# Attention reordered to run all heads on the first query half before the second, with per-half head tiles, a unified output-projection job list and an earlier first-half norm

A Trainium2 kernel in Tile, reviewed for correctness before it was run.

## The reference

~~~python
import jax, jax.numpy as jnp
from jax import lax
import numpy as np
D_MODEL = 1024
BATCH = 1
SEQ = 1024
DEPTH = 1
CHUNK = 64
N_META = 16
D_MIX = D_MODEL
D_ATTN = D_MIX // 2
HEAD_DIM = 64
N_HEADS = D_ATTN // HEAD_DIM
D_POOL = D_MIX - D_ATTN
POOL_WINDOWS = (2, 4, 8, 16)
N_POOL_GROUPS = len(POOL_WINDOWS)
POOL_GROUP_DIM = D_POOL // N_POOL_GROUPS
D_IN = 3 * D_ATTN + N_HEADS + D_POOL
D_FF = ((8 * D_MODEL + 3 * 256 - 1) // (3 * 256)) * 256
Q_BLOCK = 128
EPS = 1e-6
kernel_name = "hymba_fox_poolformer_block"
def _rmsnorm(x, w):
    x32 = x.astype(jnp.float32)
    y = x32 * lax.rsqrt(jnp.mean(x32 * x32, axis=-1, keepdims=True) + EPS)
    return (y * w.astype(jnp.float32)).astype(x.dtype)
def _forgetting_attention(q, k, v, cum_logf):
    L = q.shape[2]
    scale = HEAD_DIM ** -0.5
    outs = []
    for q0 in range(0, L, Q_BLOCK):
        q1 = min(q0 + Q_BLOCK, L)
        qb = q[:, :, q0:q1]
        kp = k[:, :, :q1]
        vp = v[:, :, :q1]
        s = jnp.einsum("bhqd,bhkd->bhqk", qb, kp).astype(jnp.float32) * scale
        s = s + (cum_logf[:, :, q0:q1, None] - cum_logf[:, :, None, :q1])
        t_idx = jnp.arange(q0, q1)[:, None]
        s_idx = jnp.arange(q1)[None, :]
        s = jnp.where(s_idx <= t_idx, s, -jnp.inf)
        p = jax.nn.softmax(s, axis=-1).astype(v.dtype)
        outs.append(jnp.einsum("bhqk,bhkd->bhqd", p, vp))
    return jnp.concatenate(outs, axis=2)
def _trailing_mean_minus_self(u, window):
    L = u.shape[1]
    cs = jnp.concatenate([jnp.zeros_like(u[:, :1]), jnp.cumsum(u, axis=1)], axis=1)
    t = jnp.arange(L)
    lo = jnp.maximum(t + 1 - window, 0)
    total = cs[:, 1:] - cs[:, lo]
    count = (t + 1 - lo).astype(jnp.float32)[None, :, None]
    return total / count - u
def _layer(h, norm1_w, w_in, b_fgate, q_norm_w, k_norm_w, w_pool, pool_scale,
           w_out, norm2_w, w_gate, w_up, w_down):
    B, L, _ = h.shape
    n1 = _rmsnorm(h, norm1_w)
    proj = n1 @ w_in.astype(h.dtype)
    q, k, v, fg, u = jnp.split(
        proj, [D_ATTN, 2 * D_ATTN, 3 * D_ATTN, 3 * D_ATTN + N_HEADS], axis=-1)
    q = _rmsnorm(q.reshape(B, L, N_HEADS, HEAD_DIM), q_norm_w).transpose(0, 2, 1, 3)
    k = _rmsnorm(k.reshape(B, L, N_HEADS, HEAD_DIM), k_norm_w).transpose(0, 2, 1, 3)
    v = v.reshape(B, L, N_HEADS, HEAD_DIM).transpose(0, 2, 1, 3)
    log_f = jax.nn.log_sigmoid((fg + b_fgate.astype(fg.dtype)).astype(jnp.float32))
    cum_logf = jnp.cumsum(log_f.transpose(0, 2, 1), axis=-1)
    a_out = _forgetting_attention(q, k, v, cum_logf)
    a_out = a_out.transpose(0, 2, 1, 3).reshape(B, L, D_ATTN)
    u32 = u.astype(jnp.float32)
    pooled = jnp.stack(
        [_trailing_mean_minus_self(u32[..., g * POOL_GROUP_DIM:(g + 1) * POOL_GROUP_DIM], w)
         for g, w in enumerate(POOL_WINDOWS)], axis=2).astype(h.dtype)
    p_out = jnp.einsum("blgc,gcd->blgd", pooled, w_pool.astype(h.dtype)).reshape(B, L, D_POOL)
    p_out = p_out * pool_scale.astype(h.dtype)
    mix = jnp.concatenate([a_out, p_out], axis=-1) @ w_out.astype(h.dtype)
    h = h + mix
    n2 = _rmsnorm(h, norm2_w)
    ffn = (jax.nn.silu(n2 @ w_gate.astype(h.dtype)) * (n2 @ w_up.astype(h.dtype))) @ w_down.astype(h.dtype)
    return h + ffn
def setup_inputs(seed: int = 0) -> dict:
    key = jax.random.key(seed)
    ks = jax.random.split(key, 16)
    x = jax.random.normal(ks[0], (BATCH, SEQ, D_MODEL), jnp.float32)
    meta_tokens = jax.random.normal(ks[1], (N_META, D_MODEL), jnp.float32)
    norm1_w = 1.0 + 0.05 * jax.random.normal(ks[2], (DEPTH, D_MODEL), jnp.float32)
    w_in = jax.random.normal(ks[3], (DEPTH, D_MODEL, D_IN), jnp.float32) * D_MODEL ** -0.5
    w_in = w_in.at[:, :, 3 * D_ATTN:3 * D_ATTN + N_HEADS].multiply(0.1)
    b_fgate = 2.0 + 2.0 * jax.random.uniform(ks[4], (DEPTH, N_HEADS), jnp.float32)
    q_norm_w = 1.0 + 0.05 * jax.random.normal(ks[5], (DEPTH, HEAD_DIM), jnp.float32)
    k_norm_w = 1.0 + 0.05 * jax.random.normal(ks[6], (DEPTH, HEAD_DIM), jnp.float32)
    w_pool = jax.random.normal(ks[7], (DEPTH, N_POOL_GROUPS, POOL_GROUP_DIM, POOL_GROUP_DIM),
                               jnp.float32) * POOL_GROUP_DIM ** -0.5
    pool_scale = 1.0 + 0.1 * jax.random.normal(ks[8], (DEPTH, D_POOL), jnp.float32)
    w_out = jax.random.normal(ks[9], (DEPTH, D_MIX, D_MODEL), jnp.float32) * D_MIX ** -0.5
    norm2_w = 1.0 + 0.05 * jax.random.normal(ks[10], (DEPTH, D_MODEL), jnp.float32)
    w_gate = jax.random.normal(ks[11], (DEPTH, D_MODEL, D_FF), jnp.float32) * D_MODEL ** -0.5
    w_up = jax.random.normal(ks[12], (DEPTH, D_MODEL, D_FF), jnp.float32) * D_MODEL ** -0.5
    w_down = jax.random.normal(ks[13], (DEPTH, D_FF, D_MODEL), jnp.float32) * D_FF ** -0.5
    return {"x": x, "meta_tokens": meta_tokens, "norm1_w": norm1_w, "w_in": w_in,
            "b_fgate": b_fgate, "q_norm_w": q_norm_w, "k_norm_w": k_norm_w,
            "w_pool": w_pool, "pool_scale": pool_scale, "w_out": w_out,
            "norm2_w": norm2_w, "w_gate": w_gate, "w_up": w_up, "w_down": w_down}
def reference(x, meta_tokens, norm1_w, w_in, b_fgate, q_norm_w, k_norm_w, w_pool,
              pool_scale, w_out, norm2_w, w_gate, w_up, w_down):
    B = x.shape[0]
    meta = jnp.broadcast_to(meta_tokens.astype(x.dtype)[None], (B, N_META, D_MODEL))
    h = jnp.concatenate([meta, x], axis=1)
    for layer in range(DEPTH):
        h = _layer(h, norm1_w[layer], w_in[layer], b_fgate[layer], q_norm_w[layer],
                   k_norm_w[layer], w_pool[layer], pool_scale[layer], w_out[layer],
                   norm2_w[layer], w_gate[layer], w_up[layer], w_down[layer])
    return h[:, N_META:]
_drawn_inputs = setup_inputs
def setup_inputs(seed=0):
    import zlib
    import numpy as np
    out = dict(_drawn_inputs(seed))
    spreads = {}
    factors = {'q_norm_w': 6.835, 'k_norm_w': 6.639}
    for name, (base, spread) in spreads.items():
        noise = np.random.default_rng([zlib.crc32(name.encode()), seed]).standard_normal(out[name].shape)
        drawn = base * np.exp(spread * noise) if base else spread * noise
        out[name] = __import__('jax').numpy.asarray(drawn.astype(out[name].dtype))
    for name, factor in factors.items():
        out[name] = (out[name] * factor).astype(out[name].dtype)
    return out
~~~

## The kernel before

This version passed the check below.

Parts that the change does not touch are left out, as marked.

~~~python
from contextlib import ExitStack
import concourse.bass as bass
import concourse.tile as tile
from concourse import mybir
from concourse._compat import with_exitstack
FT = mybir.dt.float32
FR = mybir.dt.float32r
AF = mybir.ActivationFunctionType
OP = mybir.AluOpType
AX = mybir.AxisListType
D = 1024
KT = D // 128
META = 16
SEQ = 1024
L = META + SEQ
NH = 8
HD = 64
NP = NH // 2
FF = 2816
NF = FF // 128
ST = 9
EPS = 1e-6
BIG = 1e30
CH3 = ((0, 348), (348, 346), (694, 346))
CHQ = ((16, 512), (528, 512))
PRE = 1
VC, VK = 640, 6
SQ = 4
RA, LW = 10, 4
NB = (3, 6)
CW, KW, SW, W1 = 2, 2, 3, 3
TL = 3
HL, LL, LS = 8, 5, 2
LA = 3
MAXN = [(2, 0, 0), (0, 2, 2, 2, 2, 2, 2)] * 6 + [(2, 2, 2), (2, 2, 2), (0, 1, 1, 1, 1, 0, 0), (0,) * 7]
SUBV = 4
MID = 1
VST = 3
AGE = 2
RAMP = 1
FILL = [11 / 37] * 8 + [.75] * 6 + [2] * 2
CJ, XW = {1: (0, 1), 2: (2, 3), 3: (4, 5), 4: (6, 7)}, 3
@with_exitstack
def block_kernel(ctx, tc, hT, n1w, w_f, w_v, w_u, w_qk, b_f, qnw, knw, w_pool, pscale, w_out, n2w, w_g, w_up, w_d, outT):
    nc = tc.nc
    U = ctx.enter_context(tc.tile_pool(name="U", bufs=1))
    DR = ctx.enter_context(tc.tile_pool(name="DR", bufs=1, space=bass.MemoryType.DRAM))
    PSP = ctx.enter_context(tc.tile_pool(name="PSP", bufs=8, space=bass.MemoryType.PSUM))
    ctx.enter_context(tc.manual_schedule())
    NU, NHS, NAUX = 41, 10, 3
# ... lines 51 to 54 left out
    def ut(cols, dt=FT, s="u"):
        return U.tile([128, cols], dt, tag="u", bufs=NU, padded_shape=None, name=nm(s))
    def hs(cols, dt=FT, s="h"):
        return U.tile([128, cols], dt, tag="hs", bufs=NHS, name=nm(s))
    def ps(s="ps"):
        return PSP.tile([128, 512], FT, tag="ps", name=nm(s))
    def const(shape, dt, s):
        return U.tile(shape, dt, name=s, bufs=1)
# ... lines 63 to 65 left out
    V, A, G = nc.vector, nc.scalar, nc.gpsimd
# ... lines 67 to 103 left out
    psc = const([128, 4], FT, "psc")
    bfg = const([128, NH], FT, "bfg")
    nc.sync.dma_start(n1, n1w)
    def split_w(stage, cols, mk, he, le):
        h, l = mk(cols, FR, "wh"), mk(cols, FR, "wl")
        if he is A:
            A.activation(h, stage, AF.Copy)
        else:
            he.tensor_copy(h, stage)
# ... lines 113 to 118 left out
    def aux(cols, dt=FT, s="ax"):
        return U.tile([128, cols], dt, tag="aux", bufs=NAUX, name=nm(s))
# ... lines 121 to 152 left out
    for k in range(KT):
# ... lines 154 to 179 left out
        W = slice(128 * k, 128 * k + 128)
# ... lines 181 to 205 left out
    vst, vsd = [], DR.tile([ST, 128, 192 * NH], FT, name="vsd")
    rcol = const([128, ST], FT, "rcol")
    def v_mm(j):
        sz = min(128, L - 128 * j)
        T = slice(128 * j, 128 * j + sz)
        p = ps("v")
        for k in range(KT):
            vh, vl = wv[k // 2]
            W = slice(512 * (k % 2), 512 * (k % 2) + 512)
# ... lines 215 to 252 left out
    qkd = {c: DR.tile([NP, 2, 128, L], FT, name=f"{c}d") for c in "qk"}
# ... lines 254 to 301 left out
    KAT = []
    def gates():
# ... lines 304 to 343 left out
        for j in range(ST):
            sz = min(128, L - 128 * j)
            if j % 4 == 0:
                pk = ps("kt")
            o = 128 * (j % 4)
            nc.tensor.transpose(pk.bitcast(FR)[:32, o:o + sz], kaf[:sz, 32 * j:32 * j + 32], ident[:sz, :sz])
            if j % 4 == 3 or j == ST - 1:
                A.activation(KAT[0][:32, 512 * (j // 4):512 * (j // 4) + o + sz], pk[:32, :o + sz], AF.Copy)
        yield
    order = [("q", 0)] + [(c, i) for i in range(1, NP - 1) for c in "kq"]
    order += [("u", g) for g in (3, 2, 1, 0)] + [("k", NP - 1), ("q", NP - 1)]
    staged = []
    def load_w(x):
        c, i = order[x]
        return load((w_u[i] if c == "u" else w_qk[2 * i + (c == "k")]).rearrange("p k f -> p (k f)"), 1024, aux)
    gt = gates()
    for j in range(4, ST):
# ... lines 361 to 375 left out
        if j == 7:
            staged.append(load_w(1))
            wcur = split_w(staged.pop(0), 1024, ut, A, V)
    def proj_mm(w, o, n):
        wh, wl = w
        p = ps("pj")
        for k in range(KT):
            W = slice(128 * k, 128 * k + 128)
# ... lines 384 to 388 left out
    def pool(g, u):
        src = u
        for i in range(g + 1):
            w = 1 << i
            lo = 2 * w - 1
            dst = ut(L, FT, "uw")
            G.tensor_tensor(dst[:, lo:], src[:, lo:], src[:, lo - w:L - w], op=OP.add)
            src = dst
        pooled[g] = u[:, META:]
        def last():
            V.scalar_tensor_tensor(pooled[g], src[:, META:], 1.0 / (2 << g), pooled[g], op0=OP.mult, op1=OP.subtract)
        late_u.append(last)
    mixp = [None] * 4
    def pool_map(g):
        ph, pl = psplit[g]
        h, l = ut(SEQ, FR, "mph"), ut(SEQ, FR, "mpl")
        W = slice(128 * g, 128 * g + 128)
        for b in range(2):
            S = slice(512 * b, 512 * b + 512)
            p = ps("pm")
            mm(p, wph[:, W], ph[:, S], start=True, stop=False)
            mm(p, wpl[:, W], ph[:, S], start=False, stop=False)
            mm(p, wph[:, W], pl[:, S], start=False, stop=True)
            A.activation(h[:, S], p, AF.Copy, scale=psc[:, g:g + 1])
            V.scalar_tensor_tensor(l[:, S], p, psc[:, g:g + 1], f(h)[:, S], op0=OP.mult, op1=OP.subtract)
        mixp[g] = (h, l)
    h2 = [None] * KT
    mixa = []
    def out_mm(mix, w, half):
        p = ps("o")
        S = slice(512 * half, 512 * half + 512)
        n = len(mix)
        for k in reversed(range(n)):
            h, l = mix[k]
            W = slice(128 * k, 128 * k + 128)
            mm(p, w[0][:, W], h[:, S], start=k == n - 1, stop=False)
            mm(p, w[1][:, W], h[:, S], start=False, stop=False)
            mm(p, w[0][:, W], l[:, S], start=False, stop=k == 0)
        return p
    fill_q = []
    split_done = []
    jobs = []
    def out_load(x):
        mix_of, ks, m, first = jobs[x]
        n = 128 * sum(k1 - k0 for k0, k1 in ks)
        s, o = (hs if n <= 512 else aux)(n, FT, "wos"), 0
        for k0, k1 in ks:
            nc.sync.dma_start(s[:, o:o + 128 * (k1 - k0)], w_out[m, :, k0:k1, :].rearrange("p k f -> p (k f)"))
            o += 128 * (k1 - k0)
        return s
    def h_load(x):
        if x < len(jobs) and jobs[x][3] and h2[jobs[x][2]] is None:
            h2[jobs[x][2]] = ut(SEQ, FT, "h2")
            nc.sync.dma_start(h2[jobs[x][2]], hT[:, jobs[x][2], META:])
    def out_split(s):
        n = s.shape[1]
        if n > 512:
            return split_w(s, n, aux, A, G)
        t = aux(2 * n, FR, "wo")
        h, l = t[:, :n], t[:, n:]
        A.activation(h, s, AF.Copy)
        G.tensor_tensor(l, s, f(h), op=OP.subtract)
        return h, l
    wo = {}
    post = []
    def flush():
        while post:
            post.pop(0)()
    def fill(n):
        while n and fill_q and fill_q[0][0] <= len(split_done):
            flush()
            fill_q.pop(0)[1]()
            n -= 1
    def out_job(x, b, p=None):
        mix_of, ks, m, first = jobs[x]
        if b == 0:
            if x not in wo:
                wo[x] = out_split(out_load(x))
            for y in (x + 1, x + 2):
                if y < len(jobs) and y not in wo:
                    wo[y] = out_load(y)
            h_load(x)
            h_load(x + 1)
        p = out_mm(mix_of(), wo[x], b) if p is None else p
        S = slice(512 * b, 512 * b + 512)
        post.append(lambda: V.tensor_tensor(h2[m][:, S], p, h2[m][:, S], op=OP.add))
        if b == 1:
            wo.pop(x)
        elif x + 1 < len(jobs):
            wo[x + 1] = out_split(wo[x + 1])
    def out_fill(need, mix_of, ks, ms, first):
        for m in ms:
            x = len(jobs)
            jobs.append((mix_of, ks, m, first))
            fill_q.extend([(need, lambda x=x: out_job(x, 0)), (need, lambda x=x: out_job(x, 1))])
    vhb = []
    Mc = [const([128, 4, 68], FR, f"Mc{i}") for i in range(2)]
    for t in Mc:
        G.memset(f(t), 0.0)
        V.tensor_copy(t[:, :, 64:66], onesf[:, 0:8].rearrange("p (a e) -> p a e", e=2))
    heads = {}
    def stack(h):
        dma = nc.sync.dma_start
        T, B = slice(0, 64), slice(64, 128)
        R = (T, B)[h % 2]
        Q1, Q2, K1, K2 = heads[h] = ut(SEQ, FR, "Q1"), ut(SEQ, FR, "Q2"), ut(L, FR, "K1"), ut(L, FR, "K2")
        q, k = [[qkd[c][h // 2, a, R, :n] for a in range(2)] for c, n in (("q", SEQ), ("k", L))]
        for t, P, src in ((Q1, T, q[0]), (K1, T, k[0]), (Q1, B, q[0]), (K1, B, k[1]), (Q2, T, q[1]), (K2, T, k[0])):
            dma(f(t)[P], src)
        dma(f(Q2)[64:66], f(KAT[0])[4 * h + 2:4 * h + 4, :SEQ])
        dma(f(K2)[64:68], f(KAT[0])[4 * h:4 * h + 4])
    def vload(h):
        if h < 2:
            vhb.append([ut(192 * nj, FR, "vh").rearrange("p (j c) -> p j c", c=192) for nj in (5, 4)])
        for t, j, n, sz in ((0, 0, 5, 128), (1, 5, 3, 128), (1, 8, 1, 16)):
            o = j - 5 * t
            nc.sync.dma_start(f(vhb[h % 2][t])[:sz, o:o + n], vsd[j:j + n, :sz, 192 * h:192 * h + 192].rearrange("j p c -> p j c"))
    bg = []
    def background(n):
        while n and bg:
            bg.pop(0)()
            n -= 1
    mparts = {}
    def mx_steps(h, b):
        Q1, Q2, K1, K2 = heads[h]
        mp = U.tile([128, 4, 3], FT, tag="mp", bufs=3, name=nm("mp"))
        mparts[h, b] = mp
        V.memset(mp, -3e38)
        steps = []
        for a in range(4):
            i = 4 * b + a
            T = slice(128 * i, 128 * i + 128)
            Ls = META + 128 * (i + 1)
            nch = -(-Ls // 512)
            sizes = {1: [Ls], 2: [Ls // 2] * 2, 3: [348, 346, 346]}[nch]
            o = 0
            for c, n in enumerate(sizes):
                def step(T=T, o=o, n=n, a=a, c=c, last=c == nch - 1):
                    p = ps("s")
                    mm(p[:, :n], Q1[:, T], K1[:, o:o + n], start=True, stop=False)
                    if last:
                        mm(p[:, n - 128:n], ident, maskB, start=False, stop=False)
                    mm(p[:, :n], Q2[0:66, T], K2[0:66, o:o + n], start=False, stop=True)
                    V.tensor_reduce(mp[:, a, c:c + 1], p[:, :n], op=OP.max, axis=AX.X)
                steps.append(step)
                o += n
        return steps
    mcount = [0]
    def mt(h, b):
        Q2 = heads[h][1]
        mc = Mc[mcount[0] % 2]
        mcount[0] += 1
        mx = U.tile([128, 4], FT, tag="mx", bufs=3, name=nm("mx"))
        V.tensor_reduce(mx, mparts[h, b], op=OP.max, axis=AX.X)
        V.tensor_scalar(mc[:, :, 66:67], mx[:, :, None], -1.0, None, op0=OP.mult)
        V.scalar_tensor_tensor(mc[:, :, 67:68], mx[:, :, None], -1.0, f(mc)[:, :, 66:67], op0=OP.mult, op1=OP.subtract)
        def fin():
            p = ps("mt")
            for a in range(4):
                nc.tensor.transpose(p.bitcast(FR)[:68, 128 * a:128 * a + 128], mc[:, a, :], ident)
            A.activation(Q2[64:68, 512 * b:512 * b + 512], p[64:68], AF.Copy)
        return fin
    a32 = {}
    def sp_steps(h, b):
        Q1, Q2, K1, K2 = heads[h]
        vb = vhb[h % 2]
        last_j = 4 if b == 0 else ST - 1
        state = {}
        def cols_of(j):
            lo = 128 * j - META - 512 * b
            return lo, max(lo, 0)
        def front(js, g):
            p = ps("st")
            p32, ph = ut(512, FT, "p32"), hs(512, FR, "ph")
            g["p32"], g["ph"], g["parts"] = p32, ph, []
            o = 0
            for j in js:
                sz = min(128, L - 128 * j)
                lo, c0 = cols_of(j)
                n = 512 - c0
                T, F = slice(128 * j, 128 * j + sz), slice(512 * b + c0, 512 * b + 512)
                x0 = c0 - lo
                nx = min(n, 128 - x0)
                mm(p[:sz, o:o + n], K1[:, T], Q1[:, F], start=True, stop=False)
                if nx > 0:
                    mm(p[:sz, o:o + nx], ident[:sz, :sz], maskA[:sz, x0:x0 + nx], start=False, stop=False)
                mm(p[:sz, o:o + n], K2[:68, T], Q2[:68, F], start=False, stop=True)
                if g["parts"] and g["parts"][-1][0] == sz:
                    g["parts"][-1][2] = o + n
                else:
# ... lines 579 to 588 left out
        def back(js, g):
            if js[0] == 0:
                state["pv"] = ps("pv")
            pv = state["pv"]
            ph, pl = g["P"]
            o = 0
            for j in js:
                sz = min(128, L - 128 * j)
                lo, c0 = cols_of(j)
                n = 512 - c0
                v = vb[j // 5][:sz, j % 5]
                mm(pv[:, c0:], v[:, 0:128], ph[:sz, o:o + n], start=j == 0, stop=False)
                mm(pv[:64, c0:], v[:, 128:192], ph[:sz, o:o + n], start=False, stop=False)
                mm(pv[:, c0:], v[:, 0:128], pl[:sz, o:o + n], start=False, stop=j == last_j)
                o += n
        N, Dn = slice(0, 64), slice(64, 128)
        def end_a():
            pv = state["pv"]
            r = state["r"] = ut(512, FT, "r")
            A.activation(r[Dn], pv[Dn], AF.Ln)
            A.activation(r[Dn], r[Dn], AF.Exp, scale=-1.0)
        def end_b():
            pv, r = state["pv"], state["r"]
            if h % 2 == 0 and b == 0:
                a32[h // 2] = ut(SEQ, FT, "a32")
            V.tensor_tensor(pv[Dn], pv[Dn], r[Dn], op=OP.mult)
            V.scalar_tensor_tensor(r[N], pv[Dn], 2.0, r[Dn], op0=OP.subtract, op1=OP.mult)
            E = slice(64 * (h % 2), 64 * (h % 2) + 64)
            V.scalar_tensor_tensor(a32[h // 2][E, 512 * b:512 * b + 512], pv[N], -1.0, r[N], op0=OP.mult, op1=OP.mult)
            if h % 2:
                if b == 0:
                    mixa.append((ut(SEQ, FR, "mh"), ut(SEQ, FR, "ml")))
                mh, ml = mixa[h // 2]
                S = slice(512 * b, 512 * b + 512)
                def piece():
                    A.activation(mh[:, S], a32[h // 2][:, S], AF.Copy)
                    (V if h == NH - 1 else G).tensor_tensor(ml[:, S], a32[h // 2][:, S], f(mh)[:, S], op=OP.subtract)
                bg.extend([piece] + [lambda: None] * 6 + [lambda: split_done.append(h)])
        groups = ((0,), (1,), (2, 3, 4)) if b == 0 else ((0,), (1,), (2,), (3,), (4,), (5,), (6, 7, 8))
        out = []
        for x, js in enumerate(groups):
            g = {}
            out.append((lambda js=js, g=g: front(js, g), lambda sub, g=g: mid(g, sub), lambda js=js, g=g: back(js, g),
                        (end_a, end_b) if x == len(groups) - 1 else None))
        return out
    units = [(h, b) for h in range(NH - 2) for b in range(2)] + [(h, b) for b in range(2) for h in (NH - 2, NH - 1)]
    out_fill(0, lambda: mixp, ((4, 8),), range(0, 8), True)
    out_fill(4, lambda: mixa[0:2], ((0, 2),), range(0, 8), False)
    def turn():
        now, later[:] = later[:], []
        run_later(now)
    v_evac(ST - 1, vp)
    for x, (c, i) in enumerate(order[:-1]):
        if x + 2 < len(order):
            staged.append(load_w(x + 2))
        else:
            wps = aux(512, FT, "wps")
            nc.sync.dma_start(wps, w_pool.rearrange("p g f -> p (g f)"))
        t = ut(L, FT, "u") if c == "u" else qk_tile(c, i)
        for a, (o, n) in enumerate(CHQ if c == "q" else CH3):
            p = proj_mm(wcur, o, n)
            if o < 512 and n + o < 600:
                wnext = split_w(staged.pop(0), 1024, ut, A, V)
            now, later[:] = later[:], []
            if o > 512 and late_u:
                late_u.pop(0)()
            if c == "u":
                V.tensor_tensor(t[:, o:o + n], p[:, :n], rb[:, o:o + n], op=OP.mult)
            else:
                S = slice(o - META, o - META + n) if c == "q" else slice(o, o + n)
                qk_evac(p, n, slice(o, o + n), kw if c == "k" else qw, t, S)
            run_later(now)
            if x + 2 == len(order):
                psplit[3 - a] = split_w(pooled[3 - a], SEQ, ut, A, V)
                if a == 2:
                    wo[0] = out_load(0)
                    wph, wpl = split_w(wps, 512, aux, A, V)
        if c == "u":
            pool(i, t)
# ... lines 668 to 670 left out
    for k in range(KT):
        W = slice(128 * k, 128 * k + 128)
# ... lines 673 to 677 left out
        if k == 0:
            psplit[0] = split_w(pooled[0], SEQ, ut, A, V)
            h_load(0)
            wo[1] = out_load(1)
        if k == 1:
            h_load(1)
            stack(0)
            vload(0)
        if 2 <= k < 6:
            pool_map(5 - k)
        if k == 6:
            wo[0] = out_split(wo[0])
    for p, (o, n) in zip(pb, CHQ):
        qk_evac(p, n, slice(o, o + n), qw, t, slice(o - META, o - META + n))
    s0 = mx_steps(*units[0])
    for x in range(5):
        fill(1)
        turn()
        if x:
            s0.pop(0)()
        if x == 2:
            stack(1)
    s0.pop(0)()
    fin = mt(*units[0])
    fill(1)
    fin()
    acc = [None, None]
    wc = []
    def wc_prep(i):
        s = hs(512, FT, "wos")
        nc.sync.dma_start(s.rearrange("p (m c) -> p m c", m=2), w_out[2 * i:2 * i + 2, :, 2:4, :].rearrange("m p k f -> p m (k f)"))
        t = ut(1024, FR, "wc")
        A.activation(t[:, :512], s, AF.Copy)
        G.tensor_tensor(t[:, 512:], s, f(t)[:, :512], op=OP.subtract)
        for m in range(2):
            wc.append((t[:, 256 * m:256 * m + 256], t[:, 512 + 256 * m:768 + 256 * m]))
    def c_job(m, b):
        p = out_mm(mixa[2:4], wc[m], b)
        S = slice(512 * b, 512 * b + 512)
        V.tensor_tensor(h2[m][:, S], p, h2[m][:, S], op=OP.add)
        sq = hs(512, FT, "sq2")
        A.activation(sq, h2[m][:, S], AF.Square)
        if m == 0:
            acc[b] = sq
        else:
            (V if b else G).tensor_tensor(acc[b], acc[b], sq, op=OP.add)
    def spill(ms, b):
        for m in ms:
            nc.sync.dma_start(h2d[m][:, 512 * b:512 * b + 512], h2[m][:, 512 * b:512 * b + 512])
    h2d = [DR.tile([128, SEQ], FT, name=f"h2d{m}") for m in range(KT)]
    r2 = [None, None]
    comb = {}
    def norm2(b):
        st = {}
        def n_a():
            st["a"] = split_w(acc[b], 512, hs, A, V)
        def n_b():
            ah, al = st["a"]
            p, st["t"] = ps("n2"), hs(512, FT, "t2")
            mm(p, ones, ah, start=True, stop=False)
            mm(p, ones, al, start=False, stop=True)
            V.tensor_scalar(st["t"], p, 1.0 / D, EPS, op0=OP.mult, op1=OP.add)
        def n_c():
            r2[b] = hs(512, FT, "r2")
# ... lines 742 to 746 left out
    def x_half(k, b):
        S = slice(512 * b, 512 * b + 512)
        V.scalar_tensor_tensor(h2[k][:, S], h2[k][:, S], n2[:, k:k + 1], r2[b], op0=OP.mult, op1=OP.mult)
    def x_split(name, k, src, e):
        c = ut(1024, FR, "cb")
        comb.setdefault(name, [None] * 4)[k] = c
        A.activation(c[:, :512], src, AF.Copy)
        dl.append((name, lambda: e.tensor_tensor(c[:, 512:], src, f(c)[:, :512], op=OP.subtract)))
    def x_pieces(b):
        def one(k):
            if k < KT:
                x_half(k, b)
            if k:
                x_split(f"B{k // 5 + 1}{b + 1}", (k - 1) % 4, h2[k - 1][:, 512 * b:512 * b + 512], V)
        return [(("X", b, k - 1), lambda k=k: one(k)) for k in range(KT + 1)]
    pq, dl = [], []
    def work(n):
        while n and (pq or dl):
            now, dl[:] = dl[:], []
            if pq:
                pq.pop(0)[1]()
            for _, g in now:
                g()
            n -= 1
    def need(tag, name):
        while tag and any(t == tag for t, _ in pq):
            work(1)
        for x in [x for x in dl if x[0] == name]:
            x[1]()
            dl.remove(x)
    def norm_pieces(b, n):
        g = norm2(b)
        pq.append((None, g[0]))
        pq.extend([(None, lambda: None)] * n + [(None, x) for x in g[1:]])
    for m in range(KT):
        fill_q.append((7, lambda m=m: c_job(m, 0)))
    def first_half():
        spill(range(KT), 0)
        norm_pieces(0, NB[0])
        xp, wp = x_pieces(0), [[(None, lambda u=u, n=n: w0_prep(u, n)) for n in ns for u in range(2)] for ns in ((11, 21), (12, 22))]
        pq.extend(xp[:5] + wp[0] + xp[5:] + wp[1])
    fill_q.append((7, first_half))
    ahead = units[1:]
    mq, fins, ready = [], [], {units[0]}
    step, share = 0, 0.0
    def max_next(k):
        while k:
            if not mq:
                if not ahead or ahead[0][0] not in heads:
                    return
                u = ahead.pop(0)
                mq.extend((u, x) for x in mx_steps(*u))
            u, x = mq.pop(0)
            x()
            if not mq:
                fins.append((u, mt(*u), step))
            k -= 1
    for _ in range(RAMP):
        fill(1)
        max_next(2)
    def finish(age):
        while fins and fins[0][2] <= step - age:
            u, g, _ = fins.pop(0)
            g()
            ready.add(u)
    behind, mids, ends = [], [], []
    def drain(to):
        while len(behind) > to:
            g, e = behind.pop(0)
            for m in mids:
# ... lines 817 to 822 left out
    hidd = [DR.tile([128, SEQ], FT, name=f"hidd{i}") for i in range(NF)]
    NPR = NF // 2
    SEQ7 = (1, 2, 6, 7, 5, 3, 4)
    BOF = {1: "B11", 2: "B21", 3: "B22", 4: "T4", 5: "T1", 6: "T2", 7: "T3"}
# ... lines 827 to 830 left out
    for i in range(1, NPR):
        for u in range(2):
            stream += [(i, u, j) for j in SEQ7 if i > PRE or j > 2]
    SEQD = (1, 2, 5, 6, 4, 7, 3)
    dseq = [(j, i) for j in SEQD for i in range(NPR)]
# ... lines 836 to 838 left out
    LO, HI = slice(0, 512), slice(512, 1024)
    def h_ahead(n):
        while dnext[2] < min(n, len(horder)):
            ft = horder[dnext[2]]
            hid[ft] = load(hidd[ft], SEQ, ut)
            dnext[2] += 1
    def d_load(j, i):
        e, o = w_d[2 * i], w_d[2 * i + 1]
        if j == 7:
            return load(e, 1024, aux)
        if j != 5:
            return load({1: e[:, LO], 2: o[:, LO], 6: e[:, LO], 4: o[:, HI], 3: o[:, LO]}[j], 512, hs)
        t = aux(1024, FT, "wst")
        nc.sync.dma_start(t[:, LO], e[:, HI])
        nc.sync.dma_start(t[:, HI], o[:, HI])
        return t
    sums = {}
    def d_sum(j, i):
        w = wraw.pop((j, i))
        ha, hc = hid[2 * i], hid.get(2 * i + 1)
        if j == 5 and i % 2 == 0:
            S12[i // 2] = ut(1024, FT, "S12")
        sc = S12[i // 2][:, 512 * (i % 2):512 * (i % 2) + 512] if i // 2 in S12 else None
# ... lines 862 to 864 left out
        if j == 1:
            b = ha[:, LO]
        elif j == 2:
            b = hc[:, LO]
        elif j == 5:
            b = ha[:, LO]
            w = sub(sc, w[:, LO], w[:, HI], OP.add)
        elif j == 6:
            w = sub(sc, sc, w)
            b = sub(ha[:, LO], hc[:, HI], ha[:, LO])
        elif j == 4:
            b = sub(hc[:, LO], hc[:, LO], ha[:, LO])
        elif j == 7:
            b = ha[:, HI]
            w = sub(w[:, LO], w[:, LO], w[:, HI])
# ... lines 880 to 909 left out
    WE, UE = (V,), G
# ... lines 911 to 915 left out
    w0 = {}
    def w0_load():
        for u in range(2):
            w_raw(0, u)
    def w0_prep(u, n):
        t = w0[u, n] = ut(1024, FR, "w0")
        src = ws[0, u]["A"][n]
        A.activation(t[:, :512], src, AF.Copy)
        dl.append((("w0", n), lambda: V.tensor_tensor(t[:, 512:], src, f(t)[:, :512], op=OP.subtract)))
    def w_prep(x):
        i, u, j = stream[x]
        d = ws[i, u]
        B = d["A"]
        E = WE[x % len(WE)]
# ... lines 930 to 965 left out
    def evac(x, p):
        i, u, j = stream[x]
        d = ws[i, u]
        def tt(out, other):
            V.tensor_tensor(out, p, other, op=OP.add)
        if j == 1:
            d["x"] = hs(512, FT, "ex")
            A.activation(d["x"], p, AF.Copy)
        elif j == 2:
            t = hs(512, FT, "e11")
            tt(t, d["x"])
            block(i, u, 0, 0, t)
        elif j == 6:
            tt(d["x"], d["x"])
        elif j == 7:
            d["u3"] = hs(512, FT, "eu3")
            tt(d["u3"], d["x"])
        elif j == 5:
            t = hs(512, FT, "e22")
            tt(t, d["u3"])
            tt(d["x"], d["x"])
            block(i, u, 1, 1, t)
        elif j == 3:
            tt(d["x"], d["x"])
            block(i, u, 0, 1, d["x"])
# ... lines 991 to 995 left out
    for e in stream:
        if e[:2] not in raws:
            raws.append(e[:2])
    first = {e: next(x for x, y in enumerate(stream) if y[:2] == e) for e in raws}
    done_prep = [0]
    def w_ahead(x):
        while raws and first[raws[0]] <= x + RA:
            w_raw(*raws.pop(0))
        while done_prep[0] < len(stream) and done_prep[0] <= x + LW:
            w_prep(done_prep[0])
            done_prep[0] += 1
    T2s = []
    def t_pieces():
        lo, hi = slice(0, 512), slice(512, 1024)
        out = []
        def one(k):
            if k < 4:
                a, c = h2[k], h2[k + 4]
                V.tensor_tensor(a[:, lo], a[:, hi], a[:, lo], op=OP.subtract)
                T2s.append(hs(512, FT, "T2"))
                V.tensor_tensor(T2s[k], c[:, hi], a[:, lo], op=OP.subtract)
            if k:
                a, c = h2[k - 1], h2[k + 3]
                x_split("T2", k - 1, T2s[k - 1], V)
                V.tensor_tensor(a[:, hi], c[:, hi], a[:, hi], op=OP.subtract)
                V.tensor_tensor(c[:, lo], c[:, lo], T2s[k - 1], op=OP.subtract)
        for k in range(5):
            out.append(("T2", lambda k=k: one(k)))
        for name, o, S in (("T3", 0, hi), ("T1", 0, lo), ("T4", 4, lo)):
            for k in range(4):
                out.append((name, lambda k=k, o=o, S=S, name=name: x_split(name, k, h2[k + o][:, S], V)))
        return out
    for n, (h, b) in enumerate(units):
        while (h, b) not in ready:
            if any(u == (h, b) for u, _, _ in fins):
                finish(0)
            else:
                max_next(1)
        if b == 0 and 0 < h < NH - 2:
            stack(h + 1)
        if (h, b) == (NH - 3, 1):
            stack(NH - 1)
        if (h, b) == (NH - 2, 0):
            bg.extend([lambda i=i: wc_prep(i) for i in range(4)])
        if b == 1 and h < NH - 2 or (h, b) == (NH - 1, 0):
            background(99)
            vload(h + 1 if b else h)
        for x, (front, mid, back, end) in enumerate(sp_steps(h, b)):
            step += 1
            finish(AGE)
            front()
            now, ends[:] = ends[:], []
            mids.append(mid)
            if len(mids) > MID:
                mids.pop(0)(V if step % SUBV == 0 else G)
            if n == len(units) - 1:
                work(XW)
                if x == 4:
                    w0_load()
            flush()
            max_next(MAXN[n][x])
            for e in now:
                e()
            behind.append((back, end))
            if len(behind) > LA:
                g, e = behind.pop(0)
                g()
                if e:
                    e[0]()
                    ends.append(e[1])
            background(3)
            share += FILL[n]
            while share >= 1:
                fill(1)
                share -= 1
    while behind:
        drain(len(behind) - 1)
        fill(1)
        work(XW)
    for e in ends:
        e()
    background(99)
    fill(99)
    flush()
    def first_pair(b, between):
        banks = [[ps("gu") for a in range(2)] for u in range(2)]
        for k in range(KT):
            need(("X", b, k), f"B{k // 4 + 1}{b + 1}")
            c = comb[f"B{k // 4 + 1}{b + 1}"][k % 4]
            W, Wl = slice(128 * (k % 4), 128 * (k % 4) + 128), slice(512 + 128 * (k % 4), 640 + 128 * (k % 4))
            for u in range(2):
                for a in range(2):
                    m = 10 * a + 11 + k // 4
                    while (u, m) not in w0:
                        work(1)
                    need(None, ("w0", m))
                    p, w = banks[u][a], w0[u, m]
                    mm(p, w[:, W], c[:, :512], start=k == 0, stop=False)
                    mm(p, w[:, Wl], c[:, :512], start=False, stop=False)
                    mm(p, w[:, W], c[:, 512:], start=False, stop=k == KT - 1)
            between(k)
            work(KW)
        for u in range(2):
            for a in range(2):
                block(0, u, a, b, None, banks[u][a])
    late = []
    def run_stream(lo, hi):
        for x in range(lo, hi):
            e = stream[x]
            need(BOF[e[2]], BOF[e[2]])
            w_ahead(x)
            p = product(x)
            for g in late:
                g()
            late.clear()
            if len(waiting) > 1 or x > len(stream) - 3:
                stores()
            evac(x, p)
            work(SW)
            if x >= len(stream) - 6:
                h_ahead(x - len(stream) + 7)
            if x == len(stream) - 3:
                d_ahead(0)
    def second_half(k):
        for m in CJ.get(k, ()):
            c_job(m, 1)
            spill((m,), 1)
        if k == max(CJ):
            norm_pieces(1, NB[1])
            pq.extend(x_pieces(1) + t_pieces())
        if k >= W1:
            w_ahead(k - KT)
    first_pair(0, second_half)
    run_stream(0, 4 * PRE)
    first_pair(1, lambda k: None)
    w0.clear()
    stores()
    run_stream(4 * PRE, len(stream))
    stores()
    ux, up5, up4, todo = [ut(1024, FT, "dx") for _ in range(2)], [], [], []
    def of(ts, m):
        return ts[m // 2][:, 512 * (m % 2):512 * (m % 2) + 512]
    def res_load(r, b):
        out = []
        for m in range(4):
            t = hs(512, FT, "res")
            nc.sync.dma_start(t, h2d[4 * r + m][:, 512 * b:512 * b + 512])
            out.append(t)
        return out
    def add(e, out, p, q):
        e.tensor_tensor(out, p, q, op=OP.add)
    def give(r, b, m, t):
        todo.append(lambda: A.dma_start(outT[4 * r + m][:, 512 * b:512 * b + 512], t))
    def d_evac(j, m, p):
        x = of(ux, m)
        if j == 1:
            A.activation(x, p, AF.Copy)
        elif j == 2:
            t = res.pop(0)
            add(V, t, p, t)
            give(0, 0, m, t)
        elif j == 5:
            A.activation(of(up5, m), p, AF.Copy)
        elif j == 4:
            A.activation(of(up4, m), p, AF.Copy)
        elif j == 6:
            add(V, x, p, x)
            t = res.pop(0)
            last.append(t)
            slow.append(lambda: (add(V, t, t, x), add(V, t, t, of(up5, m))))
        elif j == 7:
            t5, t4 = of(up5, m), of(up4, m)
            add(V, x, p, x)
            slow.append(lambda: (add(V, t4, t4, x), give(1, 0, m, t4)))
            slow.append(lambda: (add(V, t5, t5, x), give(1, 1, m, t5)))
    RES = {2: (0, 0, lambda m: of(ux, m)), 6: (0, 1, None), 4: (1, 1, lambda m: of(up5, m)),
           7: (1, 0, lambda m: of(up4, m))}
    last, slow = [], []
    res, done = [], []
    def part(j, steps, m, p):
        for i in steps:
            w, h = dparts[j, i]
            W, Wl = slice(128 * m, 128 * m + 128), slice(512 + 128 * m, 640 + 128 * m)
            mm(p, w[:, W], h[:, LO], start=i == 0, stop=False)
            mm(p, w[:, Wl], h[:, LO], start=False, stop=False)
            mm(p, w[:, W], h[:, HI], start=False, stop=i == NPR - 1)
    for y, j in enumerate(SEQD):
        if j in (5, 4):
            (up5 if j == 5 else up4).extend(ut(1024, FT, "dp") for _ in range(2))
        pb = [ps("d") for _ in range(4)]
        tl = TL if j == SEQD[-1] else 0
        for i in range(NPR - tl):
# ... lines 1188 to 1190 left out
            dparts.pop((j, i))
            while todo:
                todo.pop(0)()
            if done:
# ... lines 1195 to 1218 left out
def kernel(**inputs):
# ... lines 1220 to 1251 left out
    for name, x in arrays.items():
        x = np.ascontiguousarray(x)
        feed[f"in_{name}"] = x
        args.append(nc.dram_tensor(f"in_{name}", x.shape, mybir.dt.from_np(x.dtype), kind="ExternalInput").ap())
    args.append(nc.dram_tensor("outT", (KT, 128, SEQ), FT, kind="ExternalOutput").ap())
# ... lines 1257 to 1262 left out
~~~

## The change

The change walks attention as `units = [(h, b) for b in range(2) for h in range(NH)]`, so the first 512 query rows finish for every head halfway through. Their output projection, residual add and sum of squares can then run as fill work under the second half's attention. Q and K are staged per (head, half) in smaller tiles, two or three units ahead, V is loaded one unit ahead, and the mixed result is one tile per head pair and half. All `w_out` products go through one `out_jobs` list, whose last group is run inside `first_pair`.

~~~diff
--- before.py
+++ after.py
@@ -31,16 +31,16 @@
 CW, KW, SW, W1 = 2, 2, 3, 3
 TL = 3
 HL, LL, LS = 8, 5, 2
 LA = 3
-MAXN = [(2, 0, 0), (0, 2, 2, 2, 2, 2, 2)] * 6 + [(2, 2, 2), (2, 2, 2), (0, 1, 1, 1, 1, 0, 0), (0,) * 7]
+MAXN = [(2, 2, 1)] * 7 + [(3, 3, 3)] + [(2, 2, 1, 1, 1, 1, 1)] * 8
 SUBV = 4
 MID = 1
 VST = 3
 AGE = 2
 RAMP = 1
-FILL = [11 / 37] * 8 + [.75] * 6 + [2] * 2
-CJ, XW = {1: (0, 1), 2: (2, 3), 3: (4, 5), 4: (6, 7)}, 3
+FILL = [8 / 24] * 8 + [12 / 35] * 5 + [4 / 14] * 2 + [2 / 7]
+CJ, XW, XN = {1: (0, 1), 2: (2, 3), 3: (4, 5), 4: (6, 7)}, 2, 12
 @with_exitstack
 def block_kernel(ctx, tc, hT, n1w, w_f, w_v, w_u, w_qk, b_f, qnw, knw, w_pool, pscale, w_out, n2w, w_g, w_up, w_d, outT):
     nc = tc.nc
     U = ctx.enter_context(tc.tile_pool(name="U", bufs=1))
@@ -412,113 +412,119 @@
             A.activation(h[:, S], p, AF.Copy, scale=psc[:, g:g + 1])
             V.scalar_tensor_tensor(l[:, S], p, psc[:, g:g + 1], f(h)[:, S], op0=OP.mult, op1=OP.subtract)
         mixp[g] = (h, l)
     h2 = [None] * KT
-    mixa = []
-    def out_mm(mix, w, half):
+    mixa = {}
+    def mix_pool(b):
+        return [[t[:, 512 * b:512 * b + 512] for t in x] for x in mixp]
+    def mix_heads(p0, p1):
+        return lambda b: [(mixa[i, b][:, :512], mixa[i, b][:, 512:]) for i in range(p0, p1)]
+    def out_mm(mix, w):
         p = ps("o")
-        S = slice(512 * half, 512 * half + 512)
         n = len(mix)
         for k in reversed(range(n)):
             h, l = mix[k]
             W = slice(128 * k, 128 * k + 128)
-            mm(p, w[0][:, W], h[:, S], start=k == n - 1, stop=False)
-            mm(p, w[1][:, W], h[:, S], start=False, stop=False)
-            mm(p, w[0][:, W], l[:, S], start=False, stop=k == 0)
+            mm(p, w[0][:, W], h, start=k == n - 1, stop=False)
+            mm(p, w[1][:, W], h, start=False, stop=False)
+            mm(p, w[0][:, W], l, start=False, stop=k == 0)
         return p
-    fill_q = []
-    split_done = []
-    jobs = []
+    fill_q, split_done, jobs, wo = [], [], [], {}
+    acc, post = [None, None], []
     def out_load(x):
-        mix_of, ks, m, first = jobs[x]
-        n = 128 * sum(k1 - k0 for k0, k1 in ks)
-        s, o = (hs if n <= 512 else aux)(n, FT, "wos"), 0
-        for k0, k1 in ks:
-            nc.sync.dma_start(s[:, o:o + 128 * (k1 - k0)], w_out[m, :, k0:k1, :].rearrange("p k f -> p (k f)"))
-            o += 128 * (k1 - k0)
+        _, k0, k1, m = jobs[x][:4]
+        s = hs(128 * (k1 - k0), FT, "wos")
+        nc.sync.dma_start(s, w_out[m, :, k0:k1, :].rearrange("p k f -> p (k f)"))
         return s
-    def h_load(x):
-        if x < len(jobs) and jobs[x][3] and h2[jobs[x][2]] is None:
-            h2[jobs[x][2]] = ut(SEQ, FT, "h2")
-            nc.sync.dma_start(h2[jobs[x][2]], hT[:, jobs[x][2], META:])
     def out_split(s):
         n = s.shape[1]
-        if n > 512:
-            return split_w(s, n, aux, A, G)
         t = aux(2 * n, FR, "wo")
         h, l = t[:, :n], t[:, n:]
         A.activation(h, s, AF.Copy)
         G.tensor_tensor(l, s, f(h), op=OP.subtract)
         return h, l
-    wo = {}
-    post = []
+    def h_load(x):
+        if x < KT and h2[x] is None:
+            h2[x] = ut(SEQ, FT, "h2")
+            nc.sync.dma_start(h2[x], hT[:, x, META:])
     def flush():
         while post:
             post.pop(0)()
     def fill(n):
         while n and fill_q and fill_q[0][0] <= len(split_done):
             flush()
             fill_q.pop(0)[1]()
             n -= 1
-    def out_job(x, b, p=None):
-        mix_of, ks, m, first = jobs[x]
-        if b == 0:
-            if x not in wo:
-                wo[x] = out_split(out_load(x))
+    def out_job(x, b):
+        mix_of, k0, k1, m, halves, norm = jobs[x]
+        if b == halves[0]:
             for y in (x + 1, x + 2):
                 if y < len(jobs) and y not in wo:
                     wo[y] = out_load(y)
             h_load(x)
             h_load(x + 1)
-        p = out_mm(mix_of(), wo[x], b) if p is None else p
+        p = out_mm(mix_of(b), wo[x])
         S = slice(512 * b, 512 * b + 512)
-        post.append(lambda: V.tensor_tensor(h2[m][:, S], p, h2[m][:, S], op=OP.add))
-        if b == 1:
+        def add():
+            V.tensor_tensor(h2[m][:, S], p, h2[m][:, S], op=OP.add)
+            if norm:
+                sq = hs(512, FT, "sq2")
+                A.activation(sq, h2[m][:, S], AF.Square)
+                if m == 0:
+                    acc[b] = sq
+                else:
+                    (V if b else G).tensor_tensor(acc[b], acc[b], sq, op=OP.add)
+        post.append(add)
+        if b == halves[0] and x + 1 < len(jobs):
+            wo[x + 1] = out_split(wo[x + 1])
+        if b == halves[-1]:
             wo.pop(x)
-        elif x + 1 < len(jobs):
-            wo[x + 1] = out_split(wo[x + 1])
-    def out_fill(need, mix_of, ks, ms, first):
-        for m in ms:
+    def out_jobs(need, mix_of, k0, k1, halves, norm=False):
+        for m in range(KT):
             x = len(jobs)
-            jobs.append((mix_of, ks, m, first))
-            fill_q.extend([(need, lambda x=x: out_job(x, 0)), (need, lambda x=x: out_job(x, 1))])
-    vhb = []
+            jobs.append((mix_of, k0, k1, m, halves, norm))
+            if need is not None:
+                fill_q.extend((need, lambda x=x, b=b: out_job(x, b)) for b in halves)
+    vhb = [[None, None], [None, None]]
     Mc = [const([128, 4, 68], FR, f"Mc{i}") for i in range(2)]
     for t in Mc:
         G.memset(f(t), 0.0)
         V.tensor_copy(t[:, :, 64:66], onesf[:, 0:8].rearrange("p (a e) -> p a e", e=2))
     heads = {}
-    def stack(h):
+    def stack(h, b):
         dma = nc.sync.dma_start
         T, B = slice(0, 64), slice(64, 128)
         R = (T, B)[h % 2]
-        Q1, Q2, K1, K2 = heads[h] = ut(SEQ, FR, "Q1"), ut(SEQ, FR, "Q2"), ut(L, FR, "K1"), ut(L, FR, "K2")
-        q, k = [[qkd[c][h // 2, a, R, :n] for a in range(2)] for c, n in (("q", SEQ), ("k", L))]
+        n = 640 + 400 * b
+        Q, K1, K2 = ut(1024, FR, "Q"), ut(n, FR, "K1"), ut(n, FR, "K2")
+        Q1, Q2 = Q[:, :512], Q[:, 512:]
+        heads[h, b] = Q1, Q2, K1, K2
+        q, k = [[qkd[c][h // 2, a, R, S] for a in range(2)] for c, S in (("q", slice(512 * b, 512 * b + 512)), ("k", slice(0, n)))]
         for t, P, src in ((Q1, T, q[0]), (K1, T, k[0]), (Q1, B, q[0]), (K1, B, k[1]), (Q2, T, q[1]), (K2, T, k[0])):
             dma(f(t)[P], src)
-        dma(f(Q2)[64:66], f(KAT[0])[4 * h + 2:4 * h + 4, :SEQ])
-        dma(f(K2)[64:68], f(KAT[0])[4 * h:4 * h + 4])
-    def vload(h):
-        if h < 2:
-            vhb.append([ut(192 * nj, FR, "vh").rearrange("p (j c) -> p j c", c=192) for nj in (5, 4)])
-        for t, j, n, sz in ((0, 0, 5, 128), (1, 5, 3, 128), (1, 8, 1, 16)):
-            o = j - 5 * t
+        dma(f(Q2)[64:66], f(KAT[0])[4 * h + 2:4 * h + 4, :512])
+        dma(f(K2)[64:68], f(KAT[0])[4 * h:4 * h + 4, :n])
+    def vload(h, b):
+        for t, j, n, sz in ((0, 0, 5, 128), (1, 5, 3, 128), (1, 8, 1, 16))[:1 + 2 * b]:
+            o, nj = j - 5 * t, 5 - t
+            if vhb[h % 2][t] is None:
+                vhb[h % 2][t] = ut(192 * nj, FR, "vh").rearrange("p (j c) -> p j c", c=192)
             nc.sync.dma_start(f(vhb[h % 2][t])[:sz, o:o + n], vsd[j:j + n, :sz, 192 * h:192 * h + 192].rearrange("j p c -> p j c"))
     bg = []
     def background(n):
         while n and bg:
             bg.pop(0)()
             n -= 1
     mparts = {}
     def mx_steps(h, b):
-        Q1, Q2, K1, K2 = heads[h]
+        Q1, Q2, K1, K2 = heads[h, b]
         mp = U.tile([128, 4, 3], FT, tag="mp", bufs=3, name=nm("mp"))
         mparts[h, b] = mp
         V.memset(mp, -3e38)
         steps = []
         for a in range(4):
             i = 4 * b + a
-            T = slice(128 * i, 128 * i + 128)
+            T = slice(128 * a, 128 * a + 128)
             Ls = META + 128 * (i + 1)
             nch = -(-Ls // 512)
             sizes = {1: [Ls], 2: [Ls // 2] * 2, 3: [348, 346, 346]}[nch]
             o = 0
@@ -534,9 +540,9 @@
                 o += n
         return steps
     mcount = [0]
     def mt(h, b):
-        Q2 = heads[h][1]
+        Q2 = heads[h, b][1]
         mc = Mc[mcount[0] % 2]
         mcount[0] += 1
         mx = U.tile([128, 4], FT, tag="mx", bufs=3, name=nm("mx"))
         V.tensor_reduce(mx, mparts[h, b], op=OP.max, axis=AX.X)
@@ -545,13 +551,13 @@
         def fin():
             p = ps("mt")
             for a in range(4):
                 nc.tensor.transpose(p.bitcast(FR)[:68, 128 * a:128 * a + 128], mc[:, a, :], ident)
-            A.activation(Q2[64:68, 512 * b:512 * b + 512], p[64:68], AF.Copy)
+            A.activation(Q2[64:68], p[64:68], AF.Copy)
         return fin
     a32 = {}
     def sp_steps(h, b):
-        Q1, Q2, K1, K2 = heads[h]
+        Q1, Q2, K1, K2 = heads[h, b]
         vb = vhb[h % 2]
         last_j = 4 if b == 0 else ST - 1
         state = {}
         def cols_of(j):
@@ -565,9 +571,9 @@
             for j in js:
                 sz = min(128, L - 128 * j)
                 lo, c0 = cols_of(j)
                 n = 512 - c0
-                T, F = slice(128 * j, 128 * j + sz), slice(512 * b + c0, 512 * b + 512)
+                T, F = slice(128 * j, 128 * j + sz), slice(c0, 512)
                 x0 = c0 - lo
                 nx = min(n, 128 - x0)
                 mm(p[:sz, o:o + n], K1[:, T], Q1[:, F], start=True, stop=False)
                 if nx > 0:
@@ -608,33 +614,34 @@
             A.activation(r[Dn], pv[Dn], AF.Ln)
             A.activation(r[Dn], r[Dn], AF.Exp, scale=-1.0)
         def end_b():
             pv, r = state["pv"], state["r"]
-            if h % 2 == 0 and b == 0:
-                a32[h // 2] = ut(SEQ, FT, "a32")
+            if h % 2 == 0:
+                a32[h // 2, b] = ut(512, FT, "a32")
             V.tensor_tensor(pv[Dn], pv[Dn], r[Dn], op=OP.mult)
             V.scalar_tensor_tensor(r[N], pv[Dn], 2.0, r[Dn], op0=OP.subtract, op1=OP.mult)
             E = slice(64 * (h % 2), 64 * (h % 2) + 64)
-            V.scalar_tensor_tensor(a32[h // 2][E, 512 * b:512 * b + 512], pv[N], -1.0, r[N], op0=OP.mult, op1=OP.mult)
+            V.scalar_tensor_tensor(a32[h // 2, b][E], pv[N], -1.0, r[N], op0=OP.mult, op1=OP.mult)
             if h % 2:
-                if b == 0:
-                    mixa.append((ut(SEQ, FR, "mh"), ut(SEQ, FR, "ml")))
-                mh, ml = mixa[h // 2]
-                S = slice(512 * b, 512 * b + 512)
+                t, a = ut(1024, FR, "mh"), a32.pop((h // 2, b))
+                mixa[h // 2, b] = t
                 def piece():
-                    A.activation(mh[:, S], a32[h // 2][:, S], AF.Copy)
-                    (V if h == NH - 1 else G).tensor_tensor(ml[:, S], a32[h // 2][:, S], f(mh)[:, S], op=OP.subtract)
+                    A.activation(t[:, :512], a, AF.Copy)
+                    (V if h == NH - 1 else G).tensor_tensor(t[:, 512:], a, f(t)[:, :512], op=OP.subtract)
                 bg.extend([piece] + [lambda: None] * 6 + [lambda: split_done.append(h)])
         groups = ((0,), (1,), (2, 3, 4)) if b == 0 else ((0,), (1,), (2,), (3,), (4,), (5,), (6, 7, 8))
         out = []
         for x, js in enumerate(groups):
             g = {}
             out.append((lambda js=js, g=g: front(js, g), lambda sub, g=g: mid(g, sub), lambda js=js, g=g: back(js, g),
                         (end_a, end_b) if x == len(groups) - 1 else None))
         return out
-    units = [(h, b) for h in range(NH - 2) for b in range(2)] + [(h, b) for b in range(2) for h in (NH - 2, NH - 1)]
-    out_fill(0, lambda: mixp, ((4, 8),), range(0, 8), True)
-    out_fill(4, lambda: mixa[0:2], ((0, 2),), range(0, 8), False)
+    units = [(h, b) for b in range(2) for h in range(NH)]
+    out_jobs(0, mix_pool, 4, 8, (0, 1))
+    out_jobs(4, mix_heads(0, 4), 0, 4, (0,), True)
+    out_jobs(6, mix_heads(0, 2), 0, 2, (1,))
+    out_jobs(None, mix_heads(2, 4), 2, 4, (1,), True)
+    C1 = len(jobs) - KT
     def turn():
         now, later[:] = later[:], []
         run_later(now)
     v_evac(ST - 1, vp)
@@ -680,10 +687,11 @@
             h_load(0)
             wo[1] = out_load(1)
         if k == 1:
             h_load(1)
-            stack(0)
-            vload(0)
+            stack(*units[0])
+            vload(*units[0])
+            stack(*units[1])
         if 2 <= k < 6:
             pool_map(5 - k)
         if k == 6:
             wo[0] = out_split(wo[0])
@@ -695,33 +703,13 @@
         turn()
         if x:
             s0.pop(0)()
         if x == 2:
-            stack(1)
+            stack(*units[2])
     s0.pop(0)()
     fin = mt(*units[0])
     fill(1)
     fin()
-    acc = [None, None]
-    wc = []
-    def wc_prep(i):
-        s = hs(512, FT, "wos")
-        nc.sync.dma_start(s.rearrange("p (m c) -> p m c", m=2), w_out[2 * i:2 * i + 2, :, 2:4, :].rearrange("m p k f -> p m (k f)"))
-        t = ut(1024, FR, "wc")
-        A.activation(t[:, :512], s, AF.Copy)
-        G.tensor_tensor(t[:, 512:], s, f(t)[:, :512], op=OP.subtract)
-        for m in range(2):
-            wc.append((t[:, 256 * m:256 * m + 256], t[:, 512 + 256 * m:768 + 256 * m]))
-    def c_job(m, b):
-        p = out_mm(mixa[2:4], wc[m], b)
-        S = slice(512 * b, 512 * b + 512)
-        V.tensor_tensor(h2[m][:, S], p, h2[m][:, S], op=OP.add)
-        sq = hs(512, FT, "sq2")
-        A.activation(sq, h2[m][:, S], AF.Square)
-        if m == 0:
-            acc[b] = sq
-        else:
-            (V if b else G).tensor_tensor(acc[b], acc[b], sq, op=OP.add)
     def spill(ms, b):
         for m in ms:
             nc.sync.dma_start(h2d[m][:, 512 * b:512 * b + 512], h2[m][:, 512 * b:512 * b + 512])
     h2d = [DR.tile([128, SEQ], FT, name=f"h2d{m}") for m in range(KT)]
@@ -777,23 +765,20 @@
     def norm_pieces(b, n):
         g = norm2(b)
         pq.append((None, g[0]))
         pq.extend([(None, lambda: None)] * n + [(None, x) for x in g[1:]])
-    for m in range(KT):
-        fill_q.append((7, lambda m=m: c_job(m, 0)))
     def first_half():
         spill(range(KT), 0)
         norm_pieces(0, NB[0])
-        xp, wp = x_pieces(0), [[(None, lambda u=u, n=n: w0_prep(u, n)) for n in ns for u in range(2)] for ns in ((11, 21), (12, 22))]
-        pq.extend(xp[:5] + wp[0] + xp[5:] + wp[1])
-    fill_q.append((7, first_half))
+        pq.extend(x_pieces(0))
+    fill_q.insert(24, (4, first_half))
     ahead = units[1:]
     mq, fins, ready = [], [], {units[0]}
     step, share = 0, 0.0
     def max_next(k):
         while k:
             if not mq:
-                if not ahead or ahead[0][0] not in heads:
+                if not ahead or ahead[0] not in heads:
                     return
                 u = ahead.pop(0)
                 mq.extend((u, x) for x in mx_steps(*u))
             u, x = mq.pop(0)
@@ -802,9 +787,9 @@
                 fins.append((u, mt(*u), step))
             k -= 1
     for _ in range(RAMP):
         fill(1)
-        max_next(2)
+        max_next(3)
     def finish(age):
         while fins and fins[0][2] <= step - age:
             u, g, _ = fins.pop(0)
             g()
@@ -1030,29 +1015,25 @@
             if any(u == (h, b) for u, _, _ in fins):
                 finish(0)
             else:
                 max_next(1)
-        if b == 0 and 0 < h < NH - 2:
-            stack(h + 1)
-        if (h, b) == (NH - 3, 1):
-            stack(NH - 1)
-        if (h, b) == (NH - 2, 0):
-            bg.extend([lambda i=i: wc_prep(i) for i in range(4)])
-        if b == 1 and h < NH - 2 or (h, b) == (NH - 1, 0):
-            background(99)
-            vload(h + 1 if b else h)
+        while len(heads) < min(len(units), n + (4 if n < 6 else 3)):
+            stack(*units[len(heads)])
+        if n == len(units) - 1:
+            pq.extend((None, lambda u=u, c=c: w0_prep(u, c)) for c in (11, 21, 12, 22) for u in range(2))
+            w0_load()
         for x, (front, mid, back, end) in enumerate(sp_steps(h, b)):
             step += 1
             finish(AGE)
             front()
             now, ends[:] = ends[:], []
             mids.append(mid)
             if len(mids) > MID:
                 mids.pop(0)(V if step % SUBV == 0 else G)
-            if n == len(units) - 1:
+            if n == len(units) - 1 and x:
                 work(XW)
-                if x == 4:
-                    w0_load()
+            elif n >= XN:
+                work(1)
             flush()
             max_next(MAXN[n][x])
             for e in now:
                 e()
@@ -1063,8 +1044,10 @@
                 if e:
                     e[0]()
                     ends.append(e[1])
             background(3)
+            if x == 2 and n + 1 < len(units):
+                vload(*units[n + 1])
             share += FILL[n]
             while share >= 1:
                 fill(1)
                 share -= 1
@@ -1117,11 +1100,15 @@
             if x == len(stream) - 3:
                 d_ahead(0)
     def second_half(k):
         for m in CJ.get(k, ()):
-            c_job(m, 1)
-            spill((m,), 1)
-        if k == max(CJ):
+            flush()
+            out_job(C1 + m, 1)
+            if m:
+                spill((m - 1,), 1)
+        if k == max(CJ) + 1:
+            flush()
+            spill((KT - 1,), 1)
             norm_pieces(1, NB[1])
             pq.extend(x_pieces(1) + t_pieces())
         if k >= W1:
             w_ahead(k - KT)
~~~

## The check

The check is the build for the chip, then a run in the instruction-level simulator with its race detector on. The run must end, and the outputs must be finite and agree with the reference within bounds. The ways it can end:

A. it passes
B. a data race: two accesses to the same memory (SBUF, PSUM or DRAM) that nothing orders, a PSUM bank conflict among them
C. a semaphore race: a wait that different increments can meet, or an increment or clear that is not ordered with a wait and can change what the wait sees
D. deadlock or hang: instructions wait on each other for ever, whether the build finds the cycle, the simulator stops, or the run times out
E. NaN or inf turns up in an output or on the way
F. wrong values: finite, but they differ from the reference by more than the check allows
G. a read of memory that was never written or still holds another tile's data, or an access out of bounds
H. the build refuses the kernel: no space, an operand or instruction that the hardware rules do not allow, or a check of the builder such as low-precision accumulation
I. the chip stops the program with an error

## The review, before the run

**Query and key tiles.** `stack(h, b)` fills Q1, Q2, K1 and K2 from `qkd` with `n = 640 + 400 * b`. For b=0 the groups reach j=4, so columns 512:640 are read and are present. The largest `Ls` is 528. For b=1, n is 1040 = L.

Q indices are now local: `T = slice(128 * a, ...)` and `F = slice(c0, 512)`. `cols_of` still subtracts `512 * b`, so the two agree.

The Q2 rows take `KAT[...][4h+2:4h+4, :512]` for both halves. That would be wrong for position-dependent rows. However, `fin` replaces rows 64:66 with the ones in `Mc`. The same KAT rows multiply the negated maximum on the K side, so they are ones in every column. Q2 rows 68 and up are never read.

**V buffers.** `vload(*units[n + 1])` runs at x == 2 and overwrites the buffer of unit n-1. With LA = 3, the last back of unit n-1 is popped in that same step, above the call. Parity h%2 equals n%2. `vb` is the list itself, so the second tile, created at n=7 and n=8, is visible.

**Maximum and `Mc`.** Units have 5 or 9 steps and MAXN issues at most 3 per step. The same `Mc` is rewritten two `mt` calls later, at least 10 steps of max work, so four loop steps or more. `finish(AGE)` emits `fin` after two. Unit n is always in `heads` before the `not in ready` loop, so that loop ends.

**Job order.** `wo[x + 1]` is split by job x, and jobs run 0..31 in sequence. Job 23 prepares `wo[C1]` with C1 = 24. Needs 4 and 6 match `split_done`: (1,0), (3,0), (5,0), (7,0), then (1,1), (3,1). The last group runs after `background(99)`.

`fill_q.insert(24, (4, first_half))` looks wrong at first. Six entries have already been popped, so index 24 lands after six of the need-6 jobs rather than directly after the norm jobs. Those jobs touch only columns 512:, and `fill` flushes first, so the spill and `acc[0]` are complete. `need(("X", b, k), ...)` forces the pieces before use, and `fill(99)` guarantees `first_half` has run. This costs overlap, not correctness.

**Second half.** `flush()` precedes each `out_job(C1 + m, 1)`, then `spill((m - 1,), 1)`. At k = 5 the last add is flushed and row 7 spilled before `norm_pieces(1, ...)`. All eight are spilled once.

**Slots.** The schedule is manual, so the live count is checked at each point. This deserves the least trust, because some allocations are not visible.
- u at n=5: heads 12, mixp 8, h2 7, mixa 2, a32 1, r 1, vh 2, KAT 1, p32 and its low part at most 5: 39 of 41.
- u at n=8, x=2: heads 9, vh 4, h2 8, mixp 8, mixa 3, a32 1, r 1, KAT 1, p32 about 4: 39.
- u at n=15: heads 3, vh 4, h2 8, mixa up to 4, p32 5, a32 and r 2, raw weights about 4, w0 8: 38.
- u at k == 1 of the last projection: seven tiles for stack and V against six before, while x tiles are being freed.
- hs at a norm flush: ph 4, low parts 3 if they live there, one raw w_out, acc and sq: 10 of 10. The late `first_half` keeps the norm's extra two tiles out of the attention steps.
- aux: two `wo` tiles, three slots.
- PSUM: four `gu` banks, one pending `o`, one `n2`.

By these counts, the switch from 4 to 3 units held at n = 6 is what keeps n = 8 inside the limit.

**Numerics and races.** Products are the same terms, grouped differently. The one-tile `mh` layout has its halves written by `piece` and read by `mix_heads` consistently. Tile tracks every rewrite in program order, and no reader is emitted before its writer.

Chances: A 0.78, B 0.02, C 0.01, D 0.08, E 0.01, F 0.05, G 0.02, H 0.03, I 0.00.

Forecast: A

## The result

The version passed the check. It also gave the right result on a Trainium2 chip.

## Why

The check passed and the chip result was right, so the orderings below held in those runs. The slips named are reasoned from the code and were not run.

**V buffers.** `vload(*units[n + 1])` fills the buffer chosen by `h % 2`. Because `NH` is 8, unit n + 1 shares its buffer with unit n - 1. With `LA = 3`, `if len(behind) > LA:` pops in trip x of unit n the group from three trips earlier. The last `back` of unit n - 1 therefore comes out at x == 2, and `if x == 2 and n + 1 < len(units):` stands below it in the same trip. With `LA = 4`, or the call at x == 1, that `back` would be emitted after the overwrite and would multiply by another head's V. Program-order tracking would accept this and give wrong values.

**Key length.** `n = 640 + 400 * b` gives 640 columns for the first half. The group `(2, 3, 4)` reads K columns 512:640 at j = 4, and the largest `Ls` is 528. A tile of 528 columns would satisfy the maximum steps but fall short for that stationary slice. For b = 1 the length is 1040, equal to `L`.

**Ones in Q2.** `dma(f(Q2)[64:66], f(KAT[0])[4 * h + 2:4 * h + 4, :512])` takes the same columns for both halves. On the K side these KAT rows sit at 66:68 and multiply the negated maximum and its low part, so they must be ones. A position-dependent row there would need the column range of its half.

**Maximum steps.** Apart from the first unit, the first half needs 7 × 5 steps, which rows 0 to 6 of `MAXN` supply. The second half needs 8 × 9 steps, which row 7 and rows 8 to 14 supply. `RAMP` puts three steps in front. `len(heads)` is kept at n + 2 or more until all sixteen units are stacked, so `ahead[0] not in heads` does not starve the wait for `ready`.

**Output jobs.** Each job but the last splits `wo[x + 1]`, so jobs must run in index order. `C1` is 24, and job 23 prepares `wo[24]`. `fill(99)` comes after `background(99)`, so every need is met and job 23 has run before `out_job(C1 + m, 1)`.

In `fill_q.insert(24, (4, first_half))`, six entries are gone by then, 26 remain, and 18 of those precede the need-6 second-half jobs. Any index from 18 on changes when the work is queued but not which adds to columns 0:512 precede it; a smaller index would put it before some of the norm jobs. `first_half` therefore follows six jobs that touch columns 512: only. `flush()` in `fill` has already emitted the adds that build columns 0:512 and `acc[0]`. `need(("X", b, k), ...)` later forces any pieces still queued.

**Deferred adds.** The last group's adds used to be emitted at once by `c_job`; they now go through `out_job`, which posts them, and three lines account for that. `flush()` comes before each `out_job(C1 + m, 1)`. `spill((m - 1,), 1)` stores the row whose add has just been emitted. `if k == max(CJ) + 1:` flushes before row 7 is stored and `norm_pieces(1, NB[1])` is queued. Under the old condition, with no flush, row 7 would be missing from `acc[1]` when it is split. Under the old `spill((m,), 1)`, each row would be stored before its add.

**Slots.** Heads cost three `u` tiles per unit. `n + (4 if n < 6 else 3)` drops from twelve to nine live tiles before the second V tiles and the third and fourth `mixa` tiles arrive.

The evidence does not settle how close each tag came to its limit, because some allocations are in lines left out. It also gives no timing, so whether the late `first_half` costs time is unknown.

## On a chip

The reported chip run agrees, which covers that run and its inputs; other inputs and other starting states are not shown. The Trainium skill's page on PSUM says that colliding reads return wrong data, that colliding writes are mostly dropped, and that the written bits persist from one kernel to the next on a core within a process. A simulator pass alone would have left open whether the chip's timing and starting state are kind to the kernel.

## The review in hindsight

The forecast was right. What decided it was setting emission order against buffer reuse: the popped `back` stands above `vload` at x == 2, and the `flush()` calls stand before each late spill and before the second norm. Counting the popped entries also closed the odd-looking `insert(24, ...)`.

One step is argued loosely. The review says of the Q2 rows that "`fin` replaces rows 64:66 with the ones in `Mc`". The maximum steps read `Q2[0:66, T]` before `fin` runs, so that replacement protects only the later scores. The review's next sentence, that the KAT rows are ones in every column, is what makes the maximum steps safe.

"This costs overlap, not correctness" is half unmeasured, since no timing is shown. The slot counts include estimates for code that is not printed. The pass shows that the slots sufficed, not that each total was exact.

## What to carry to other kernels

When a loop is reordered around rotating buffers, find the last emitted reader of each buffer under the software lag and check that the refill stands below it in the code and that something makes the refill wait for it. When an operation becomes deferred, find every later store, sum or split that assumed it had already been emitted, and look for the flush between them. When a queue position is a literal index, count the entries already popped, then check which entries must come before that position and whether a later forced completion covers the rest.
